# A change to a kernel

A Trainium2 kernel in Tile. Each change is traced through the code before it is run; then its result is given, and at the end why.

## The inputs

From the reference program:

~~~python
D_MODEL = 1024
BATCH = 1
SEQ = 512
DEPTH = 2
GRID_W = 64
CTX_LEN = 256
N_EVEN = (DEPTH + 1) // 2
N_ODD = DEPTH // 2
S5_WIDTH = D_MODEL // 2
S5_GROUP = 16
S5_GROUPS = S5_WIDTH // S5_GROUP
S5_STATE = 64
NA_WIDTH = D_MODEL - S5_WIDTH
NA_HEAD_DIM = 64
NA_HEADS = NA_WIDTH // NA_HEAD_DIM
NA_WIN_R = 8
NA_WIN_C = 16
IN_WIDTH = S5_WIDTH + 3 * NA_WIDTH
MIX_WIDTH = S5_WIDTH + NA_WIDTH
D_FF = 4 * D_MODEL
N_MOD = 6
EPS = 1e-6
NEG_INF = -1e30
kernel_name = 'hybrid_s5_natten_fnet_dit_trunk'
_drawn_inputs = setup_inputs
def setup_inputs(seed: int = 0) -> dict:
    key = jax.random.key(seed)
    ks = jax.random.split(key, 24)
    f32 = jnp.float32
    def nrm(k, shape, std):
        return jax.random.normal(k, shape, f32) * std
    G, P, H = S5_GROUPS, S5_STATE, S5_GROUP
    x = nrm(ks[0], (BATCH, SEQ, D_MODEL), 1.0)
    c = nrm(ks[1], (BATCH, D_MODEL), 1.0)
    ctx = nrm(ks[2], (BATCH, CTX_LEN, D_MODEL), 1.0)
    c_ctx = nrm(ks[3], (D_MODEL,), 1.0)
    w_mod = nrm(ks[4], (DEPTH, D_MODEL, N_MOD * D_MODEL), 0.5 * D_MODEL ** -0.5)
    b_mod = nrm(ks[5], (DEPTH, N_MOD * D_MODEL), 0.02)
    norm_g = 1.0 + nrm(ks[6], (DEPTH, 4, D_MODEL), 0.05)
    w_in = nrm(ks[7], (N_EVEN, D_MODEL, IN_WIDTH), D_MODEL ** -0.5)
    w_out_even = nrm(ks[8], (N_EVEN, MIX_WIDTH, D_MODEL), MIX_WIDTH ** -0.5)
    s5_lam_re = -0.5 + nrm(ks[9], (N_EVEN, 2, G, P), 0.01)
    s5_lam_im = math.pi * jnp.arange(P, dtype=f32) + nrm(ks[10], (N_EVEN, 2, G, P), 0.01)
    s5_log_dt = jax.random.uniform(ks[11], (N_EVEN, 2, G), f32, minval=math.log(1e-3), maxval=math.log(1e-1))
    s5_b_re = nrm(ks[12], (N_EVEN, 2, G, P, H), (2.0 * H) ** -0.5)
    s5_b_im = nrm(ks[13], (N_EVEN, 2, G, P, H), (2.0 * H) ** -0.5)
    s5_c_re = nrm(ks[14], (N_EVEN, 2, G, H, P), (2.0 * P) ** -0.5)
    s5_c_im = nrm(ks[15], (N_EVEN, 2, G, H, P), (2.0 * P) ** -0.5)
    s5_d = nrm(ks[16], (N_EVEN, S5_WIDTH), 1.0)
    s5_w_glu = nrm(ks[17], (N_EVEN, S5_WIDTH, S5_WIDTH), S5_WIDTH ** -0.5)
    na_rpb = nrm(ks[18], (N_EVEN, NA_HEADS, 2 * NA_WIN_R - 1, 2 * NA_WIN_C - 1), 0.1)
    w_fourier = nrm(ks[19], (N_ODD, D_MODEL, D_MODEL), D_MODEL ** -0.5)
    w_ff1 = nrm(ks[20], (DEPTH, D_MODEL, D_FF), D_MODEL ** -0.5)
    w_ff2 = nrm(ks[21], (DEPTH, D_FF, D_MODEL), D_FF ** -0.5)
    return {'x': x, 'c': c, 'ctx': ctx, 'c_ctx': c_ctx, 'w_mod': w_mod, 'b_mod': b_mod, 'norm_g': norm_g,
            'w_in': w_in, 'w_out_even': w_out_even, 's5_lam_re': s5_lam_re, 's5_lam_im': s5_lam_im,
            's5_log_dt': s5_log_dt, 's5_b_re': s5_b_re, 's5_b_im': s5_b_im, 's5_c_re': s5_c_re,
            's5_c_im': s5_c_im, 's5_d': s5_d, 's5_w_glu': s5_w_glu, 'na_rpb': na_rpb,
            'w_fourier': w_fourier, 'w_ff1': w_ff1, 'w_ff2': w_ff2}
def setup_inputs(seed=0):
    import zlib
    import numpy as np
    out = dict(_drawn_inputs(seed))
    spreads = {}
    factors = {'s5_lam_re': 8.0,
     's5_b_re': 3.148,
     's5_b_im': 3.249,
     's5_c_re': 3.163,
     's5_c_im': 3.212,
     'na_rpb': 8.0}
    for name, (base, spread) in spreads.items():
        noise = np.random.default_rng([zlib.crc32(name.encode()), seed]).standard_normal(out[name].shape)
        drawn = base * np.exp(spread * noise) if base else spread * noise
        out[name] = __import__('jax').numpy.asarray(drawn.astype(out[name].dtype))
    for name, factor in factors.items():
        out[name] = (out[name] * factor).astype(out[name].dtype)
    return out
~~~

## The kernel

This version passes the check below. Parts that the changes do not touch are left out, as marked.

~~~python
import math
from contextlib import ExitStack
import concourse.bass as bass
import concourse.tile as tile
from concourse import mybir
F32 = mybir.dt.float32
F32R = mybir.dt.float32r
U32 = mybir.dt.uint32
I32 = mybir.dt.int32
AF = mybir.ActivationFunctionType
ALU = mybir.AluOpType
AX = mybir.AxisListType
PSUM = bass.MemoryType.PSUM
DRAM = bass.MemoryType.DRAM
D = 1024
S = 512
C = 256
FF = 4096
EPS = 1e-6
MULT, ADD, SUB, MAX, MIN = ALU.mult, ALU.add, ALU.subtract, ALU.max, ALU.min
MAGIC = 12582912.0
PI_LO = 3.1415925
TURN = 4294966784.0
# ... lines 24 to 28 left out
class Weights:
    SIZE = 2056
    def __init__(self, nc, raws, pairs):
        self.nc, self.pools = nc, {"wraw": raws, "whi": pairs, "wlo": pairs}
        self.n = {"wraw": 0, "whi": 0, "wlo": 0}
    def _tile(self, dt, tag, n0, n1):
        n = self.n[tag]
        self.n[tag] += 1
        pool = self.pools[tag][n % len(self.pools[tag])]
        t = pool.tile([128, self.SIZE], dt, tag=tag, name=f"{tag}{n}", bufs=self.pools[tag].count(pool))
        return t[:, 0:n0 * n1].rearrange("p (a b) -> p a b", a=n0)
    def raw(self, src, n0, n1):
        t = self._tile(F32, "wraw", n0, n1)
        if src is not None:
            self.nc.sync.dma_start(t, src)
        return t
    def slot(self, n0, n1):
        return self._tile(F32R, "whi", n0, n1), self._tile(F32R, "wlo", n0, n1)
    def split(self, t, n0, n1, pair=None):
        hi, lo = pair or self.slot(n0, n1)
        self.nc.scalar.copy(hi, t)
        self.nc.vector.tensor_tensor(lo, t, hi.bitcast(F32), SUB)
        return hi, lo
    def pair(self, src, n0, n1, pair=None):
        return self.split(self.raw(src, n0, n1), n0, n1, pair)
    def table(self, hi_lo, n0, n1):
        parts = self.slot(n0, n1)
        for t, src in zip(parts, hi_lo):
            self.nc.gpsimd.dma_start(t, src)
        return parts
def interleave(*gens):
    live = list(gens)
    while live:
        for g in list(live):
            for _ in range(g[1]):
                try:
                    next(g[0])
                except StopIteration:
                    live.remove(g)
                    break
def chain(*gens):
    for g in gens:
        yield from g
def trunk(tc, I, out, dump=None):
    nc = tc.nc
    V, A, P, T, SY = nc.vector, nc.scalar, nc.gpsimd, nc.tensor, nc.sync
    es = ExitStack()
    def pool(name, bufs=1, side=None, space=None):
        if space is DRAM:
            return tc.tile_pool(name=name, bufs=bufs, space=space)
        kw = {} if space is None else {"space": space}
        return tc.tile_pool(name=name, bufs=bufs, side=side, reuse_waits="tile", **kw)
    def mm3(ps, lh, ll, rh, rl, start, stop):
        T.matmul(ps, lh, rh, start=start, stop=False)
        T.matmul(ps, lh, rl, start=False, stop=False)
        T.matmul(ps, ll, rh, start=False, stop=stop)
    with es:
        cst = es.enter_context(pool("cst"))
        sml = es.enter_context(pool("sml", bufs=4))
        drp = es.enter_context(pool("drp", space=DRAM))
        wp = es.enter_context(pool("wp", side="right"))
        bigp = es.enter_context(pool("bigp", side="right"))
        ps = es.enter_context(pool("ps", space=PSUM))
        W = Weights(nc, [wp, wp], [wp, wp])
        def ps_mm(nm="mm"):
            return ps.tile([128, 512], F32, tag="mm", name=nm, bufs=6)
        def ps_t(nm="pt"):
            return ps.tile([128, 512], F32, tag="pt", name=nm, bufs=2)
        def big(tag, dt, nm, n=4096):
            return bigp.tile([128, n], dt, tag=tag, name=nm)
        sx = ExitStack()
        s5 = sx.enter_context(pool("s5", side="right"))
        K0 = s5.tile([128, 234], F32, name="K0")
        SY.dma_start(K0, I["cst"])
        cT = K0[:, 0:16].rearrange("p (k c) -> p k c", c=2)
        bm1, bm0, ng = K0[:, 16:24], K0[:, 24:32], K0[:, 32:40]
        lam, ldt, sel = K0[:, 40:168].rearrange("p (c n) -> p c n", c=2), K0[:, 168:232], K0[0:4, 232:234]
        ident = cst.tile([128, 128], F32, name="ident")
        A.dma_start(ident, I["ident"])
        ones = cst.tile([128, 128], F32, name="ones")
        P.memset(ones, 1.0)
        vec = cst.tile([128, 6, 8], F32, name="vec")
        A.dma_start(vec, I["vec"])
        mhalf = cst.tile([128, 1], F32, name="mhalf")
        P.memset(mhalf, -0.5)
        quart = s5.tile([128, 1], I32, name="quart")
        P.memset(quart, 1 << 30)
        nidx = s5.tile([128, 98], I32, name="nidx")
        cs = cst.tile([128, 8, 2], F32, name="cs")
        csr = s5.tile([128, 8, 4], F32R, name="csr")
        A.activation(cs, cT, AF.Tanh, scale=0.5)
# ... lines 120 to 123 left out
        def rstd(src, junk):
            ss = sml.tile([128, 1], F32, tag="ss", name="ss")
            A.activation(junk, src, AF.Square, accum_out=ss)
            ms = sml.tile([128, 1], F32, tag="ms", name="ms")
            P.tensor_scalar(ms, ss, 1.0 / D, EPS, MULT, ADD)
            r = sml.tile([128, 1], F32, tag="rstd", name="rstd")
            P.tensor_tensor(r, ms, mhalf, ALU.pow)
            return r
        def split_to(hi, lo, src):
            A.copy(hi, src)
            V.tensor_tensor(lo, src, hi.bitcast(F32), SUB)
        def gemv_sum(p, layer, slot, bias):
            acc = p.tile([128, D], F32, tag="gacc", name="gacc", bufs=1)
# ... lines 137 to 149 left out
            return acc
        def gemv_row(p, layer, slot, dst, norm, plus):
            acc = yield from gemv_sum(p, layer, slot, True)
            SY.dma_start(dst, I["norm_g"][layer, norm:norm + 1].to_broadcast([128, D]))
            for hf in range(2):
                pg = ps_t("grow")
                cols = slice(hf * 512, hf * 512 + 512)
                T.matmul(pg, ones, acc[:, cols], start=True, stop=True)
                if plus:
                    V.scalar_tensor_tensor(dst[:, cols], pg, 1.0, dst[:, cols], ADD, MULT)
                else:
                    V.tensor_tensor(dst[:, cols], pg, dst[:, cols], MULT)
            yield
        def gemv_cols(p, layer, slot, dst, b, g):
            acc = yield from gemv_sum(p, layer, slot, False)
            pg = ps_t("gcol")
            for k in range(8):
                T.matmul(pg[:, 2 * k:2 * k + 2], acc[:, k * 128:k * 128 + 128], ones[:, 0:2], start=True, stop=True)
            if g is None:
                V.tensor_tensor(dst, pg[:, 0:16:2], vec[:, b], ADD)
            else:
                V.scalar_tensor_tensor(dst, pg[:, 0:16:2], 1.0, vec[:, b], ADD, ADD)
                V.tensor_tensor(dst, dst, vec[:, g], MULT)
            yield
# ... lines 174 to 176 left out
        XY = s5.tile([128, 2, 64, 9], F32, name="XY")
        FK = s5.tile([128, 2, 64, 8], F32, name="FK")
        Fi = s5.tile([128, 32], I32, name="Fi")
        lam8 = s5.tile([128, 32], F32, name="lam8")
        dT = s5.tile([16, 32], F32, name="dT")
        def win(i):
            return W.pair(I["w_in"][0, :, i * 256:(i + 1) * 256].rearrange("(k p) n -> p k n", p=128), 8, 256)
        def proj(dst, wh, wl, xh, xl):
            for k in range(8):
                mm3(dst, wh[:, k], wl[:, k], xh[:, k], xl[:, k], k == 0, k == 7)
# ... lines 187 to 190 left out
        def load_mod(k):
            wm = wmp.tile([128, 8, 2, 128], F32, tag="wm", name="wm")
            for s_, slot in enumerate((1, 0)):
                SY.dma_start(wm[:, :, s_], I["w_mod"][0, :, slot * D + k * 128: slot * D + (k + 1) * 128]
                             .rearrange("(k p) n -> p k n", p=128))
            return wm
        wms = {0: load_mod(0)}
        xt = []
        for t in range(6):
            src = I["xP"][t * 128:(t + 1) * 128] if t < 4 else I["ctx"][(t - 4) * 128:(t - 3) * 128]
            x_ = st1.tile([128, D], F32, name=f"xt{t}")
            (A if t % 2 else SY).dma_start(x_, src)
            xt.append(x_)
        wms[1] = load_mod(1)
        def cmul(dre, dim_, src, bre, bim, t1, t2):
            V.tensor_tensor(t1, src, bre, MULT)
            V.tensor_tensor(t2, src, bim, MULT)
            V.tensor_tensor(dre, t1[:, 0], t2[:, 1], SUB)
            V.tensor_tensor(dim_, t1[:, 1], t2[:, 0], ADD)
        with pool("s5t", side="right") as st:
            def small(nm, n=64):
                return st.tile([128, n], F32, name=nm)
            A.dma_start(dT, I["s5d"])
            A.dma_start(nidx, I["nidx"])
            xs, xn, xp = small("xs"), small("xn"), small("xp")
            def exp_small(dst, src):
                V.tensor_scalar(xs, src, 88.0, -87.0, MIN, MAX)
                V.tensor_scalar(xn, xs, 1.0 / math.log(2.0), MAGIC, MULT, ADD)
                V.tensor_scalar(xn, xn, MAGIC, None, SUB)
                V.scalar_tensor_tensor(xs, xn, -LN2A, xs, MULT, ADD)
                V.scalar_tensor_tensor(xs, xn, -LN2B, xs, MULT, ADD)
                V.tensor_scalar(xp, xs, 1.0 / 5040.0, None, MULT)
                for f in (720.0, 120.0, 24.0, 6.0, 2.0, 1.0):
                    V.scalar_tensor_tensor(xp, xp, 1.0 / f, xs, ADD, MULT)
                V.tensor_scalar(xn, xn, 8388608.0 + 127.0, None, ADD)
                V.tensor_scalar(xn.bitcast(U32), xn.bitcast(U32), 23, None, ALU.logical_shift_left)
                V.scalar_tensor_tensor(dst, xp, 1.0, xn, ADD, MULT)
# ... lines 228 to 255 left out
            pw = st.tile([128, 2, 64, 9], F32, name="pw")
# ... lines 257 to 260 left out
            t1 = st.tile([128, 2, 64, 8], F32, name="ct1")
            t2 = st.tile([128, 2, 64, 8], F32, name="ct2")
# ... lines 263 to 284 left out
            fx = st.tile([128, 2, 64], F32, name="fx")
# ... lines 286 to 293 left out
        su = drp.tile([S, 8, 98], F32, name="su")
        kd = drp.tile([8, 16, 4, 240], F32, name="kd")
        Ac = s5.tile([128, 8, 2], F32, name="Ac")
        Bc = s5.tile([128, 8, 2], F32, name="Bc")
        P.tensor_scalar(bm1, bm1, 1.0, 1.0, MULT, ADD)
        wu = [win(0), win(1)]
        for t in range(6):
            j = zp.tile([128, D], mybir.dt.bfloat16, tag="sq", name="sq", bufs=1)
            V.tensor_scalar(xt[t], xt[t], rstd(xt[t], j), None, MULT)
        pul = [ps_mm("pul") for _ in range(4)]
        def mod_cols(k):
            wm = wms.pop(k)
            wmh = wmp.tile([128, 8, 256], F32R, tag="wmh", name="wmh")
            wml = wmp.tile([128, 8, 256], F32R, tag="wml", name="wml")
# ... lines 308 to 316 left out
            gr = zp.tile([4, 256], F32, tag="gr", name="gr")
# ... lines 318 to 322 left out
        def x_cols(k):
            for i, (hi, lo, t0, n) in enumerate(((lh, ll, 0, 4), (ch, cl, 4, 2))):
                pt = ps_t("ptx")[:, 0:n * 128]
                for j in range(n):
                    T.transpose(pt[:, j * 128:j * 128 + 128], xt[t0 + j][:, k * 128:(k + 1) * 128], ident)
                z = zp.tile([128, 512], F32, tag="z", name="z")[:, 0:n * 128]
                A.activation(hi[:, k], pt, AF.Identity, bias=Bc[:, k, i:i + 1], scale=Ac[:, k, i:i + 1])
                A.activation(z, hi[:, k].bitcast(F32), AF.Identity, bias=Bc[:, k, i:i + 1], scale=-1.0)
                V.scalar_tensor_tensor(lo[:, k], pt, Ac[:, k, i:i + 1], z, MULT, ADD)
# ... lines 332 to 345 left out
        gh = gp.tile([128, 4, S], F32, name="gh")
        qT = gp.tile([128, 4, S], F32, name="qT")
        kT = gp.tile([128, 4, S], F32, name="kT")
        kcT = gp.tile([128, 4, C], F32, name="kcT")
        vl = gp.tile([128, 5, 512], F32, name="vl")
        vc = gp.tile([128, 2, 512], F32, name="vc")
        s5b = sx.enter_context(pool("s5b", side="right"))
        for mt in range(4):
            uT = s5b.tile([128, 8, 98], F32, tag=f"t{1 + mt % 2}", name="uT")
# ... lines 355 to 399 left out
        def s5_params(b):
            g0 = b * 4
            BC = s5b.tile([128, 4, 2, 4, 16], F32, tag="BC", name="BC")
            for hf in range(2):
                SY.dma_start(BC[hf * 64:hf * 64 + 64], I["s5bc"][:, b])
            R = s5b.tile([128, 2, 4, 98], I32, tag="R", name="R", bufs=2)
# ... lines 406 to 410 left out
            Q = s5b.tile([128, 2, 4, 16, 8], F32, tag="Q", name="Q")
            CA = s5b.tile([128, 2, 4, 9, 16], F32, tag="CA", name="CA", bufs=2)
            for d in range(2):
                tmp = s5b.tile([128, 576], F32, tag="qt", name="qt")[:, 0:512].rearrange("p (g h s) -> p g h s", g=4, h=16)
# ... lines 415 to 422 left out
            Qt = s5b.tile([128, 4, 2, 2, 64], F32, tag="Qt", name="Qt", bufs=2)
# ... lines 424 to 429 left out
            for d in range(2):
                tmp = s5b.tile([128, 576], F32, tag="qt", name="qt").rearrange("p (g e h) -> p g e h", g=4, e=9)
# ... lines 432 to 439 left out
            for g2 in range(2):
                kp = ps_t("kp")[0:16].rearrange("p (j d e h) -> p j d e h", j=2, d=2, e=8)
                Kh = s5b.tile([16, 2, 15, 16], F32, tag="Kh", name="Kh")
                dd = s5b.tile([16, 2, 16], F32, tag="dd", name="dd")
# ... lines 444 to 455 left out
            M = s5b.tile([128, 4, 128], F32, tag="M", name="M")
# ... lines 457 to 461 left out
        def s5_scan(b):
# ... lines 463 to 465 left out
            U = s5b.tile([128, 4, 98], F32, tag="U", name="U", bufs=2)
            SY.dma_start(U, su[g0 * 16:g0 * 16 + 64].rearrange("(g h) i j -> (h i) g j", g=4))
            dl = s5b.tile([128, 4, 66], F32, tag="dl", name="dl")
            dc = s5b.tile([128, 4, 32], F32, tag="dc", name="dc")
# ... lines 470 to 478 left out
            t1 = s5b.tile([128, 2, 4, 98], F32, tag="t1", name="t1")
            t2 = s5b.tile([128, 2, 4, 98], F32, tag="t2", name="t2")
# ... lines 481 to 484 left out
            zl = s5b.tile([128, 2, 4, 66], F32, tag="zl", name="zl")
            zc = s5b.tile([128, 2, 4, 32], F32, tag="zc", name="zc")
# ... lines 487 to 490 left out
            def scan(z, dec):
                zf, df = z.rearrange("p c g n -> p c (g n)"), dec.rearrange("p g n -> p (g n)")
                for c in range(2):
                    V.tensor_tensor_scan(zf[0:64, c], df[0:64], zf[0:64, c], 0.0, MULT, ADD)
                    V.tensor_tensor_scan(zf[64:128, c, ::-1], df[64:128, ::-1], zf[64:128, c, ::-1], 0.0, MULT, ADD)
# ... lines 496 to 500 left out
            t1 = s5b.tile([128, 2, 4, 66], F32, tag="t1", name="t1")
            t2 = s5b.tile([128, 2, 4, 66], F32, tag="t2", name="t2")
# ... lines 503 to 505 left out
            St = s5b.tile([128, 2, 4, 64], F32, tag="St", name="St")
# ... lines 507 to 516 left out
            if b % 2 == 0:
                s5_scan.y8 = s5b.tile([64, 8, 128], F32, tag="y8", name="y8")
# ... lines 519 to 529 left out
        def s5_gen():
            for b in range(8):
                yield from s5_scan(b)
                if b + 2 < 8:
                    yield from s5_params(b + 2)
# ... lines 535 to 537 left out
        wd = drp.tile([8, 5, 8, 15, 8], F32, name="wd")
# ... lines 539 to 547 left out
        wp2 = es.enter_context(pool("wp2", side="right"))
        W.pools["whi"] = W.pools["wlo"] = W.pools["wraw"] = [wp, wp, wp2]
        rowp = es.enter_context(pool("rowp", side="right"))
        def row(tag, nm):
            return rowp.tile([128, D], F32, tag=tag, name=nm)
        G1 = row("ra", "G1")
        A2, B2, A4, B4 = (rowp.tile([128, 8], F32, name=n) for n in ("A2", "B2", "A4", "B4"))
        mixx = ExitStack()
        mixp = mixx.enter_context(pool("mixp", side="right"))
        mh = mixp.tile([128, 8, S], F32R, name="mh")
        ml = mixp.tile([128, 8, S], F32R, name="ml")
        nab = mx.enter_context(pool("nab"))
        RM = big("acc", F32, "RM")
# ... lines 561 to 579 left out
        def na_gen():
# ... lines 581 to 592 left out
            def scores(i):
# ... lines 594 to 596 left out
                if h == 0:
                    sums[ct] = sml.tile([128, 8], F32, tag="sm", name="sm")
# ... lines 599 to 604 left out
                nm = sml.tile([128, 1], F32, tag="nm", name="nm")
                V.tensor_reduce(nm, sc[:, 0:w], AX.X, MAX, negate=True)
                A.activation(pes[i % 3][:, 0:w], sc[:, 0:w], AF.Exp, bias=nm, accum_out=sums[ct][:, h:h + 1])
            def turn(i):
                pt = ps_t("ptp").rearrange("p (j n) -> p j n", j=4)
                for j, (o, _, _) in enumerate(cts[i // 8][3]):
                    T.transpose(pt[:, j], pes[i % 3][:, o:o + 128], ident)
                A.copy(pTs[i % 2], pt)
            def values(i):
                ct, h = divmod(i, 8)
                if h == 0:
                    outs[ct] = ps_mm("po").rearrange("p (h d) -> p h d", h=8)
                for j, (_, kn, vv) in enumerate(cts[ct][3]):
                    T.matmul(outs[ct][:, h], pTs[i % 2][0:kn, j], vv[:, h * 64:h * 64 + 64], start=(j == 0), stop=(j == 3))
                if h == 7:
                    rs = sml.tile([128, 8], F32, tag="rs", name="rs")
                    V.reciprocal(rs, sums[ct])
                    V.tensor_tensor(ots.rearrange("p (h d) -> p h d", h=8), outs[ct],
                                    rs[:, :, None].to_broadcast([128, 8, 64]), MULT)
            def to_mix(ct):
                pt = ps_t("pto").rearrange("p (j n) -> p j n", j=4)
                for j in range(4):
                    T.transpose(pt[:, j], ots[:, j * 128:j * 128 + 128], ident)
                split_to(mh[:, 4:8, ct * 128:ct * 128 + 128], ml[:, 4:8, ct * 128:ct * 128 + 128], pt)
# ... lines 629 to 638 left out
        def glu_gen():
            gHL = big("acc", F32R, "gHL").rearrange("p (c k n) -> p c k n", c=2, k=4)
            gH, gL = gHL[:, 0], gHL[:, 1]
            for k in range(4):
                e1 = nab.tile([128, 512], F32, tag="e1", name="e1")
# ... lines 644 to 655 left out
            for m in range(4):
                pz = ps_mm("pz")
                for k in range(4):
                    mm3(pz, wh[:, k, m * 128:m * 128 + 128], wl[:, k, m * 128:m * 128 + 128], gH[:, k], gL[:, k],
                        k == 0, k == 3)
                tz = nab.tile([128, 512], F32, tag="e1", name="tz")
                A.activation(tz, pz, AF.Tanh)
                V.scalar_tensor_tensor(tz, tz, 1.0, gh[:, m], ADD, MULT)
                split_to(mh[:, m], ml[:, m], tz)
                yield
        def wout(i, pair=None):
            hf, kk = divmod(i, 2)
            return W.pair(I["w_out"][kk * 512:kk * 512 + 512, hf * 512:hf * 512 + 512]
                          .rearrange("(k p) n -> p k n", p=128), 4, 512, pair)
        wo = {}
        def side_gen():
            yield from gemv_row(nab, 0, 2, G1, 1, False)
            yield from gemv_cols(nab, 0, 4, A2, 0, 4)
            yield from gemv_cols(nab, 0, 3, B2, 1, None)
            for i in range(3):
                wo[i] = wout(i)
                yield
# ... lines 678 to 683 left out
        h = hp.tile([128, 4, D], F32, name="h")
        wkp = es.enter_context(pool("wkp"))
        def wide(nm):
            return wkp.tile([128, D], F32, tag="rt", name=nm, bufs=3)
        def residual(t, src, G):
            junk = wkp.tile([128, 512], F32, tag="z", name="sq", bufs=2).bitcast(mybir.dt.bfloat16)
            V.scalar_tensor_tensor(src, src, rstd(src, junk), G, MULT, MULT)
            V.tensor_tensor(h[:, t], h[:, t], src, ADD)
        def normed(t):
            m = wide("m")
            V.tensor_scalar(m, h[:, t], rstd(h[:, t], m), None, MULT)
            return m
        def halves(t):
            return t.rearrange("p (c n) -> p c n", c=2)[:, :, 0:2048].rearrange("p c (k n) -> p c k n", k=8)
        def to_cols(i, ns, Ac, Bc, hi, lo):
            for k0 in range(0, 8, 2):
                pt = ps_t("ptn").rearrange("p (j n) -> p j n", j=2)
                for j in range(2):
                    k = k0 + j
                    for t in range(2):
                        T.transpose(pt[:, j, t * 128:t * 128 + 128], ns[2 * i + t][:, k * 128:(k + 1) * 128], ident)
                for j in range(2):
                    k = k0 + j
                    a, b = Ac[:, k:k + 1], Bc[:, k:k + 1]
                    z = wkp.tile([128, 512], F32, tag="z", name="z", bufs=2)[:, 0:256]
                    if j:
                        V.tensor_scalar(z, pt[:, j], a, b, MULT, ADD)
                        split_to(hi[:, i, k], lo[:, i, k], z)
                    else:
                        A.activation(hi[:, i, k], pt[:, j], AF.Identity, bias=b, scale=a)
                        A.activation(z, hi[:, i, k].bitcast(F32), AF.Identity, bias=b, scale=-1.0)
                        V.scalar_tensor_tensor(lo[:, i, k], pt[:, j], a, z, MULT, ADD)
        def acc_tile(name):
            return big("acc", F32, name).rearrange("p (t d) -> p t d", t=4)
        acts = None
        def act_tile(nm):
            return acts.tile([128, 514], F32R, tag="ah", name=nm + "h", bufs=6), \
                acts.tile([128, 514], F32R, tag="al", name=nm + "l", bufs=6)
        def small_tile(dt, nm):
            return acts.tile([128, 512], dt, tag="rl", name=nm, bufs=2)
        def load1(layer, c):
            return W.pair(I["w_ff1"][layer, :, c * 256:(c + 1) * 256].rearrange("(k p) n -> p k n", p=128), 8, 256)
        def load2(layer, p_, hf):
            return W.pair(I["w_ff2"][layer, p_ * 512:(p_ + 1) * 512, hf * 512:(hf + 1) * 512]
                          .rearrange("(k p) n -> p k n", p=128), 4, 512)
        om = acc_tile("om")
        f0 = [big(t, F32R, "f0" + t, 4104) for t in ("fh", "fl")]
        wox = ExitStack()
        woe = wox.enter_context(pool("woe"))
        wo[3] = wout(3, [woe.tile([128, 4, 512], F32R, name=n) for n in ("woh", "wol")])
        def wout_mm(t, hf):
            pt = ps_mm("po")
            for k in range(8):
                wh, wl = wo[2 * hf + k // 4]
                tk = slice(t * 128, t * 128 + 128)
                mm3(pt, mh[:, k, tk], ml[:, k, tk], wh[:, k % 4], wl[:, k % 4], k == 0, k == 7)
            A.copy(om[:, t, hf * 512:hf * 512 + 512], pt)
        fh, fl = halves(f0[0]), halves(f0[1])
        ns = {}
        w1 = {}
# ... lines 744 to 757 left out
        rw = es.enter_context(pool("rw"))
        A1r = rw.tile([128, D], F32, name="A1r")
        G2 = rw.tile([128, D], F32, tag="rb", name="G2")
        G3 = row("ra", "G3")
        if dump:
            dump("h0a", h)
        def mlp(layer, fh, fl, w1, G, late, extra, done, tail):
            acc = acc_tile("facc")
            act = {}
            def ff1(f, half=None):
# ... lines 768 to 780 left out
                ah, al = act[f]
                rl = small_tile(F32, "rl")[:, 0:n1 - n0]
                A.activation(rl, pf, AF.Relu)
                A.activation(ah[:, n0:n1], rl, AF.Square)
                V.tensor_tensor(rl, rl, rl, MULT)
                V.tensor_tensor(al[:, n0:n1], rl, ah[:, n0:n1].bitcast(F32), SUB)
            def ff2(p_):
                ws = [load2(layer, p_, hf) for hf in range(2)]
# ... lines 789 to 792 left out
                for hf, t in order:
                    pt = ps_t("pff") if p_ == 7 and t else ps_mm("pff")
                    for j in range(4):
                        ah, al = act[p_ * 4 + j]
                        tk = slice(t * 128, t * 128 + 128)
                        mm3(pt, ah[:, tk], al[:, tk], ws[hf][0][:, j], ws[hf][1][:, j], j == 0, j == 3)
                    dst = acc[:, t, hf * 512:hf * 512 + 512]
                    if p_ == 0:
                        A.copy(dst, pt)
                    else:
                        V.tensor_tensor(dst, dst, pt, ADD)
                    if p_ == 7 and hf == 1:
                        residual(t, acc[:, t], G)
                        done(t)
# ... lines 807 to 820 left out
                        ff1(4 * p_ + 5 + f)
            for _ in extra:
                pass
        hd = drp.tile([S, D], F32, name="hd")
        hr = drp.tile([255, D], F32, name="hr")
        hv = hd.rearrange("(r c i) d -> c r i d", c=8, i=8)
        alt = rw.tile([1, 258], F32R, name="alt")
        zero = rw.tile([1, 512], F32R, name="zero")
        x256 = rw.tile([128, 2, 4], F32R, name="x256")
        Bq = rw.tile([128, 5], F32, name="Bq")
        fo = {}
        def tables():
            al = wkp.tile([128, 512], F32, tag="z", name="al", bufs=2)[0:1, 0:258]
            SY.dma_start(al, I["alt"])
            A.copy(alt, al)
            zf = wkp.tile([128, 512], F32, tag="z", name="zf", bufs=2)[0:1]
            P.memset(zf, 0.0)
            A.copy(zero, zf)
            fo["S"] = W.table([I["tabS"][c].rearrange("(k p) n -> p k n", p=128) for c in range(2)], 4, 514)
            fo["f"] = [big(t, F32R, "f1" + t, 4104) for t in ("fh", "fl")]
        def fold_cols(E, m):
            V.tensor_tensor(E[:, 1:512], m[:, 1:512], m[:, 1023:512:-1], ADD)
        def fold_again(E, m):
            for i, op in ((1, SUB), (0, ADD)):
                V.tensor_tensor(m[:, i * 256 + 1:i * 256 + 256], E[:, 1:256], E[:, 511:256:-1], op)
                V.tensor_tensor(m[:, i * 256:i * 256 + 1], m[:, 0:1], m[:, 512:513], op)
        def gemv_fold(p):
            acc = yield from gemv_sum(p, 1, 0, True)
            E = wide("Eb")
            fold_cols(E, acc)
            fold_again(E, acc)
            pg = ps_t("gfold")
            for e in range(4):
                T.matmul(pg[:, 2 * e:2 * e + 2], acc[:, e * 128:e * 128 + 128], ones[:, 0:2],
                         start=True, stop=True)
            A.activation(Bq[:, 0:4], pg[:, 0:8:2], AF.Copy, scale=math.sqrt(512.0))
            T.matmul(pg[0:1, 8:10], E[:, 256:257], ones[:, 0:2], start=True, stop=True)
            A.activation(Bq[0:1, 4:5], pg[0:1, 8:9], AF.Copy, scale=math.sqrt(512.0))
            yield
        def fold(t):
            for b in range(2):
                SY.dma_start(hv[2 * t + b], h[b * 64:b * 64 + 64, t])
            m = wide("m")
            V.scalar_tensor_tensor(m, h[:, t], rstd(h[:, t], m), A1r, MULT, MULT)
            eo = wide("eo").rearrange("p (c n) -> p c n", c=2)
            fold_cols(eo[:, 0], m)
            V.tensor_tensor(eo[:, 1, 1:512], m[:, 1:512], m[:, 1023:512:-1], SUB)
            fold_again(eo[:, 0], m)
            for i, op in ((2, ADD), (3, SUB)):
                V.tensor_tensor(m[:, i * 256 + 1:i * 256 + 256], eo[:, 1, 1:256], eo[:, 1, 511:256:-1], op)
            A.copy(m[:, 512:513], eo[:, 1, 256:257])
            P.memset(m[:, 768:769], 0.0)
            split_to(x256[:, 0, t:t + 1], x256[:, 1, t:t + 1], eo[:, 0, 256:257])
            cw = slice(t * 1024, t * 1024 + 1024)
            split_to(fo["f"][0][:, cw], fo["f"][1][:, cw], m)
        def stage1(t):
            Th, Tl = fo["S"]
            if t == 0:
                fo["P"] = [ps_mm("pst") for _ in range(5)]
                for p_ in fo["P"]:
                    T.matmul(p_, zero[:, 0:128], zero, start=True, stop=False)
            ps4, nq = fo["P"][0:4], fo["P"][4]
            def tr(dst, l, c0, c1):
                T.matmul(dst, l[0], Th[:, t, c0:c1], start=False, stop=False)
                T.matmul(dst, l[0], Tl[:, t, c0:c1], start=False, stop=False)
                T.matmul(dst, l[1], Th[:, t, c0:c1], start=False, stop=False)
            for e in range(8):
                l = [f[:, t * 1024 + e * 128:t * 1024 + e * 128 + 128] for f in fo["f"]]
                tr(ps4[e // 2][:, (e % 2) * 256:(e % 2) * 256 + 256], l, *((2, 258) if e < 4 else (258, 514)))
                if e < 4:
                    tr(nq[:, 264 + 2 * e:266 + 2 * e], l, 0, 2)
            tr(nq[0:1, 0:258], [x256[:, c, t:t + 1] for c in range(2)], 0, 258)
            if t == 3:
                for p_ in fo["P"]:
                    T.matmul(p_, zero[:, 0:128], zero, start=False, stop=True)
        def done0(t):
            if t > 1:
                stage1(t - 2)
            if t:
                fold(t - 1)
        mlp(0, fh, fl, w1, G2, lambda: to_cols(1, ns, A2, B2, fh, fl), chain(
            gemv_row(rw, 0, 5, G2, 3, False), gemv_row(rw, 1, 1, A1r, 0, True), gemv_fold(rw),
            gemv_row(rw, 1, 2, G3, 1, False), gemv_cols(rw, 1, 4, A4, 2, 5), gemv_cols(rw, 1, 3, B4, 3, None)),
            done0, tables)
        if dump:
            dump("h0b", h)
        fold(3)
        SY.dma_start(hr.rearrange("t (o d) -> o t d", o=2), hd[257:512].rearrange("t (o d) -> o t d", o=2)[:, ::-1])
        stage1(2)
        stage1(3)
        WF = I["w_fourier"]
        wq = {}
        def stack3(src, o, hs, ls):
            n = src.shape[1]
            f = wkp.tile([128, 512], F32, tag="z", name="s3", bufs=2)
            P.memset(f[0:65], 0.0)
            rh = small_tile(F32R, "rh")[0:1, 0:n]
            A.copy(rh, src)
            for r in hs:
                A.copy(f[r:r + 1, 0:n], rh.bitcast(F32))
            for r in ls:
                V.tensor_tensor(f[r:r + 1, 0:n], src, rh.bitcast(F32), SUB)
            A.copy(o, f[0:65, 0:n])
        def mapw(q, pair=None):
            cols = slice(q * 256, q * 256 + 256)
            t = W.raw(None, 8, 256)
            wr, wv = t[:, 0:4], t[:, 4:8]
            for o in range(2):
                SY.dma_start(wr[:, 2 * o:2 * o + 2], WF[o:512:2, cols].rearrange("(k p) n -> p k n", p=128))
            SY.dma_start(wv[1:128, 0], I["wfr"][1:255:2, cols])
            SY.dma_start(wv[:, 1], I["wfr"][255:511:2, cols])
            SY.dma_start(wv[:, 2:4], I["wfr"][0:511:2, cols].rearrange("(k p) n -> p k n", p=128))
            P.memset(wv[0:1, 0], 0.0)
            hi, lo = pair or W.slot(8, 256)
            ws = wide("ws").rearrange("p (k n) -> p k n", k=4)
            V.tensor_tensor(ws, wr, wv, ADD)
            split_to(hi[:, 0:4], lo[:, 0:4], ws)
            V.tensor_tensor(wr, wr, wv, SUB)
            P.memset(wr[0:1, 0], 0.0)
            split_to(hi[:, 4:8], lo[:, 4:8], wr)
            w5 = small_tile(F32, "w5")[0:1, 0:256]
            SY.dma_start(w5, WF[512:513, cols])
            wn = rw.tile([65, 256], F32R, tag="wn", name="wn", bufs=4)
            stack3(w5, wn, (0, 64), (32,))
            wq[q] = hi, lo, wn
        fo["D"] = W.table([I["tabD"][c].rearrange("(k p) n -> p k n", p=128) for c in range(2)], 2, 1026)
        mapw(0)
        ps4, nq = fo["P"][0:4], fo["P"][4]
        PE_ = [f[:, 0:1032].rearrange("p (e n) -> p e n", e=4) for f in fo["f"]]
        PS_ = [f[:, 1032:2056].rearrange("p (e n) -> p e n", e=4) for f in fo["f"]]
        for i in range(2):
            pe = ps4[i].rearrange("p (e n) -> p e n", e=2)
            V.tensor_tensor(pe[:, :, 0], pe[:, :, 0], Bq[:, 2 * i:2 * i + 2], ADD)
            split_to(PE_[0][:, 2 * i:2 * i + 2, 2:258], PE_[1][:, 2 * i:2 * i + 2, 2:258], pe)
        split_to(PE_[0][:, :, 0:2], PE_[1][:, :, 0:2], nq[:, 264:272].rearrange("p (e n) -> p e n", e=4))
        V.tensor_tensor(nq[0:1, 2:3], nq[0:1, 2:3], Bq[0:1, 4:5], ADD)
        p2 = [a[0:1, 0:258] for a in act_tile("p2")]
        split_to(p2[0], p2[1], nq[0:1, 0:258])
        for i in range(2):
            split_to(PS_[0][:, 2 * i:2 * i + 2], PS_[1][:, 2 * i:2 * i + 2],
                     ps4[2 + i].rearrange("p (e n) -> p e n", e=2))
        mapw(1, [f[:, 2056:4104].rearrange("p (k n) -> p k n", k=8) for f in fo["f"]])
        Th, Tl = fo["D"]
        def feat(dst, X, e0, c0, n, row):
            for k in range(2):
                mm3(dst, Th[:, k, c0:c0 + n], Tl[:, k, c0:c0 + n], X[0][:, e0 + k], X[1][:, e0 + k],
                    k == 0, k == 1 and not row)
            if row:
                T.matmul(dst, alt[:, c0:c0 + n], p2[0], start=False, stop=False)
                T.matmul(dst, alt[:, c0:c0 + n], p2[1], start=False, stop=True)
        AB = []
        for m_ in range(4):
            ah, al = act_tile("ab")
            even, c = m_ < 2, (m_ % 2) * 128
            pa = ps_mm("pa")[:, 0:258]
            feat(pa, PE_, 0 if even else 2, c if even else 258 + c, 128, even)
            split_to(ah[:, 0:258], al[:, 0:258], pa)
            pa = ps_mm("pa")[:, 0:256]
            feat(pa, PS_, 2 if even else 0, (770 if even else 514) + c, 128, False)
            split_to(ah[:, 258:514], al[:, 258:514], pa)
            AB.append((ah, al))
        pn = ps_mm("pn")[0:1, 0:258]
        feat(pn, PE_, 0, 256, 1, True)
        ny = rw.tile([65, 258], F32R, name="ny")
        stack3(pn, ny, (0, 32), (64,))
        mapw(2)
        mapw(3)
        SY.dma_start(h[:, 0], hd[0:128])
        SY.dma_start(h[0:1, 1], hd[256:257])
        SY.dma_start(h[1:128, 1], hr[0:127])
        SY.dma_start(h[:, 2], hd[128:256])
        SY.dma_start(h[:, 3], hr[127:255])
        oa = acc_tile("oa")
        def stage3(q, j):
            hi, lo, wn = wq[q]
            cols = slice(q * 256, q * 256 + 256)
            ka = slice(2 + j * 128, 130 + j * 128)
            kb = slice(258 + j * 128, 386 + j * 128)
            def cospart(dst, ks):
                for m_ in range(4):
                    mm3(dst, AB[m_][0][:, ks], AB[m_][1][:, ks], hi[:, m_], lo[:, m_], m_ == 0, False)
                T.matmul(dst, ny[:, ks], wn, start=False, stop=True)
            pq = ps_mm("pq")
            for m_ in range(4):
                mm3(pq[:, 0:256], AB[m_][0][:, kb], AB[m_][1][:, kb], hi[:, 4 + m_], lo[:, 4 + m_], m_ == 0, m_ == 3)
            qs = wkp.tile([128, 512], F32, tag="z", name="qs", bufs=2)[:, 0:256]
            A.copy(qs, pq[:, 0:256])
            pp = ps_mm("pp")
            cospart(pp[:, 0:256], ka)
            V.scalar_tensor_tensor(oa[:, 2 * j, cols], qs, -1.0, pp[:, 0:256], MULT, ADD)
            V.tensor_tensor(oa[:, 2 * j + 1, cols], qs, pp[:, 0:256], ADD)
            if j == 0:
                p2 = ps_mm("p2")[0:2, 0:256]
                cospart(p2, slice(0, 2))
                A.copy(oa[0:1, 1, cols], p2[0:1])
        fh, fl = halves(fo["f"][0]), halves(fo["f"][1])
        ns, w1 = {}, {}
        for q in range(4):
            stage3(q, 0)
        for q in range(4):
            stage3(q, 1)
            if q == 0:
# ... lines 1023 to 1027 left out
        residual(2, oa[:, 2], G3)
        to_cols(0, ns, A4, B4, fh, fl)
        residual(3, oa[:, 3], G3)
        for t in range(2, 4):
# ... lines 1032 to 1034 left out
        def put(t):
            SY.dma_start(out[t * 128:t * 128 + 128], h[:, t])
        G4 = rw.tile([128, D], F32, tag="rb", name="G4")
        mlp(1, fh, fl, w1, G4, lambda: to_cols(1, ns, A4, B4, fh, fl), gemv_row(rw, 1, 5, G4, 3, False), put, lambda: None)
def prepare(i):
    import numpy as np
# ... lines 1041 to 1047 left out
    a["w_in"] = f(i["w_in"])
    a["ident"] = np.eye(128, dtype=np.float32)
    k0 = np.zeros((128, 234), np.float32)
    k0[:, 0:16] = np.stack([i["c"][0], i["c_ctx"]], -1).reshape(8, 128, 2).transpose(1, 0, 2).reshape(128, 16)
    k0[:, 16:24] = i["b_mod"][0, D:2 * D].reshape(8, 128).T
    k0[:, 24:32] = i["b_mod"][0, 0:D].reshape(8, 128).T
    k0[:, 32:40] = i["norm_g"][0, 0].reshape(8, 128).T
    k0[:, 40:104] = np.tile(i["s5_lam_re"][0].reshape(64, 64).T, (2, 1))
    k0[:, 104:168] = np.tile(i["s5_lam_im"][0].reshape(64, 64).T, (2, 1))
    k0[:, 168:232] = i["s5_log_dt"][0].reshape(1, 64)
    k0[0:4, 232:234] = np.tile(np.eye(2), (2, 1))
    a["cst"] = k0
    vec = [i["b_mod"][l, sl * D:(sl + 1) * D] for l, sl in ((0, 4), (0, 3), (1, 4), (1, 3))]
    vec += [i["norm_g"][0, 2], i["norm_g"][1, 2]]
    a["vec"] = f(np.stack(vec).reshape(6, 8, 128).transpose(2, 0, 1))
    bc = np.stack([i["s5_b_re"][0], i["s5_b_im"][0],
                   i["s5_c_re"][0].transpose(0, 1, 3, 2), i["s5_c_im"][0].transpose(0, 1, 3, 2)])
    a["s5bc"] = f(bc.reshape(4, 2, 8, 4, 64, 16).transpose(4, 2, 0, 1, 3, 5))
# ... lines 1066 to 1072 left out
    ck = (8 * (np.arange(4)[:, None, None] - 1) + np.arange(8)[None, None]) + np.zeros((4, 8, 8), int)
    mk = np.zeros((128, 3, 256), np.float32)
    for v, ct in enumerate((0, 1, 3)):
        q, k = cq.reshape(-1, 1) + 16 * ct, ck.reshape(1, -1) + 16 * ct
        c0 = np.clip(q - 8, 0, 48)
        mk[:, v] = np.where((k >= c0) & (k < c0 + 16), 0.0, -1e30)
    a["mask"] = mk.reshape(128, 3, 4, 64)
    a["w_glu"] = f(i["s5_w_glu"][0])
    a["w_out"] = f(i["w_out_even"][0])
    d, i2 = np.arange(256), np.arange(257)
    def two_parts(t):
        t = t.astype(np.float32)
        m, e = np.frexp(t)
        hi = np.ldexp(np.rint(m * 4096.0) / 4096.0, e).astype(np.float32)
        return np.stack([hi, t - hi])
    def angle(p, q, n):
        return 2 * np.pi * ((p[:, None] * q[None]) % n) / n
    even, odd = 2 * np.arange(256), 2 * np.arange(256) + 1
    td = np.zeros((256, 1026))
    td[:, 0:257] = np.cos(angle(d, 2 * i2, 1024))
    td[:, 258:514] = np.cos(angle(d, odd, 1024))
    td[:, 514:770] = np.sin(angle(np.where(d == 0, 256, d), odd, 1024))
    td[:, 770:1026] = np.sin(angle(d, even, 1024))
    a["tabD"] = two_parts(td / 32.0)
    t = np.arange(512).reshape(8, 8, 8).transpose(1, 0, 2).reshape(-1)
    ts = np.zeros((512, 514))
    ts[:, 0] = np.cos(np.pi * t)
    ts[:, 2:258] = np.cos(angle(t, d, 512))
    ts[:, 258:514] = np.sin(angle(t, d, 512))
    a["tabS"] = two_parts(ts / np.sqrt(512.0))
    al = np.zeros((1, 258), np.float32)
    al[0, 0:257] = (1.0 - 2.0 * (i2 % 2)) / 32.0
    a["alt"] = al
    a["wfr"] = f(i["w_fourier"][0][:512:-1])
    a["w_fourier"] = f(i["w_fourier"][0])
    a["w_ff1"] = f(i["w_ff1"])
    a["w_ff2"] = f(i["w_ff2"])
    a["s5d"] = f(i["s5_d"][0].reshape(32, 16).T)
    return a
def kernel(**inputs):
    import numpy as np
    import concourse.bacc as bacc
    from concourse.bass_utils import run_bass_kernel_spmd
    arrays = prepare({k: np.asarray(v) for k, v in inputs.items()})
    nc = bacc.Bacc("TRN2", target_bir_lowering=False, num_devices=1)
    aps = {k: nc.dram_tensor(k, v.shape, mybir.dt.from_np(v.dtype), kind="ExternalInput").ap()
           for k, v in arrays.items()}
    out = nc.dram_tensor("out", (S, D), F32, kind="ExternalOutput").ap()
    with tile.TileContext(nc, schedule_with_timeline_sim=True) as tc:
        trunk(tc, aps, out)
    r = run_bass_kernel_spmd(nc, [arrays], core_ids=[0])
    o = r.results[0]["out"]
    res = np.empty((1, S, D), np.float32)
    res[0, 0:128] = o[0:128]
    res[0, 256] = o[128]
    res[0, 385:512] = o[129:256][::-1]
    res[0, 128:256] = o[256:384]
    res[0, 257:385] = o[384:512][::-1]
    return res
~~~

## The check

Each version is built for the chip and then run in the instruction-level simulator with its race detector on. The run must end, and the outputs must be finite and agree with the reference within bounds. A version can fail by a data race, a semaphore race, a deadlock, NaN or inf, wrong values, a read of memory that it has not written, or a refusal by the build. The simulator fills memory that was never written with NaN and refuses most reads of bytes that still belong to an earlier tile. Tile gives a tile its slot at its first write; tiles of one tag take their slots in the order in which the code first writes them, while other ready work may be reordered; a deadlock over slots is found when the kernel is built.

## Change 1, to the kernel above

~~~diff
--- before.py
+++ after.py
@@ -51,11 +51,6 @@
         return hi, lo
     def pair(self, src, n0, n1, pair=None):
         return self.split(self.raw(src, n0, n1), n0, n1, pair)
-    def table(self, hi_lo, n0, n1):
-        parts = self.slot(n0, n1)
-        for t, src in zip(parts, hi_lo):
-            self.nc.gpsimd.dma_start(t, src)
-        return parts
 def interleave(*gens):
     live = list(gens)
     while live:
@@ -695,6 +690,8 @@
             return m
         def halves(t):
             return t.rearrange("p (c n) -> p c n", c=2)[:, :, 0:2048].rearrange("p c (k n) -> p c k n", k=8)
+        def halves_(t):
+            return [t[:, c * 2052:c * 2052 + 2048] for c in range(2)]
         def to_cols(i, ns, Ac, Bc, hi, lo):
             for k0 in range(0, 8, 2):
                 pt = ps_t("ptn").rearrange("p (j n) -> p j n", j=2)
@@ -824,20 +821,15 @@
         hd = drp.tile([S, D], F32, name="hd")
         hr = drp.tile([255, D], F32, name="hr")
         hv = hd.rearrange("(r c i) d -> c r i d", c=8, i=8)
-        alt = rw.tile([1, 258], F32R, name="alt")
-        zero = rw.tile([1, 512], F32R, name="zero")
-        x256 = rw.tile([128, 2, 4], F32R, name="x256")
+        alt = rw.tile([1, 258], F32, name="alt")
+        zero = rw.tile([1, 512], F32, name="zero")
+        x256 = rw.tile([128, 4], F32, name="x256")
         Bq = rw.tile([128, 5], F32, name="Bq")
         fo = {}
         def tables():
-            al = wkp.tile([128, 512], F32, tag="z", name="al", bufs=2)[0:1, 0:258]
-            SY.dma_start(al, I["alt"])
-            A.copy(alt, al)
-            zf = wkp.tile([128, 512], F32, tag="z", name="zf", bufs=2)[0:1]
-            P.memset(zf, 0.0)
-            A.copy(zero, zf)
-            fo["S"] = W.table([I["tabS"][c].rearrange("(k p) n -> p k n", p=128) for c in range(2)], 4, 514)
-            fo["f"] = [big(t, F32R, "f1" + t, 4104) for t in ("fh", "fl")]
+            SY.dma_start(alt, I["alt"])
+            P.memset(zero, 0.0)
+            fo["S"] = W.raw(I["tabS"].rearrange("(k p) n -> p k n", p=128), 4, 514)
         def fold_cols(E, m):
             V.tensor_tensor(E[:, 1:512], m[:, 1:512], m[:, 1023:512:-1], ADD)
         def fold_again(E, m):
@@ -870,26 +862,23 @@
                 V.tensor_tensor(m[:, i * 256 + 1:i * 256 + 256], eo[:, 1, 1:256], eo[:, 1, 511:256:-1], op)
             A.copy(m[:, 512:513], eo[:, 1, 256:257])
             P.memset(m[:, 768:769], 0.0)
-            split_to(x256[:, 0, t:t + 1], x256[:, 1, t:t + 1], eo[:, 0, 256:257])
-            cw = slice(t * 1024, t * 1024 + 1024)
-            split_to(fo["f"][0][:, cw], fo["f"][1][:, cw], m)
+            A.copy(x256[:, t:t + 1], eo[:, 0, 256:257])
+            fo[t] = m
         def stage1(t):
-            Th, Tl = fo["S"]
+            TS, m = fo["S"], fo.pop(t)
             if t == 0:
                 fo["P"] = [ps_mm("pst") for _ in range(5)]
                 for p_ in fo["P"]:
                     T.matmul(p_, zero[:, 0:128], zero, start=True, stop=False)
             ps4, nq = fo["P"][0:4], fo["P"][4]
             def tr(dst, l, c0, c1):
-                T.matmul(dst, l[0], Th[:, t, c0:c1], start=False, stop=False)
-                T.matmul(dst, l[0], Tl[:, t, c0:c1], start=False, stop=False)
-                T.matmul(dst, l[1], Th[:, t, c0:c1], start=False, stop=False)
+                T.matmul(dst, l, TS[:, t, c0:c1], start=False, stop=False)
             for e in range(8):
-                l = [f[:, t * 1024 + e * 128:t * 1024 + e * 128 + 128] for f in fo["f"]]
+                l = m[:, e * 128:e * 128 + 128]
                 tr(ps4[e // 2][:, (e % 2) * 256:(e % 2) * 256 + 256], l, *((2, 258) if e < 4 else (258, 514)))
                 if e < 4:
                     tr(nq[:, 264 + 2 * e:266 + 2 * e], l, 0, 2)
-            tr(nq[0:1, 0:258], [x256[:, c, t:t + 1] for c in range(2)], 0, 258)
+            tr(nq[0:1, 0:258], x256[:, t:t + 1], 0, 258)
             if t == 3:
                 for p_ in fo["P"]:
                     T.matmul(p_, zero[:, 0:128], zero, start=False, stop=True)
@@ -943,31 +932,28 @@
             wn = rw.tile([65, 256], F32R, tag="wn", name="wn", bufs=4)
             stack3(w5, wn, (0, 64), (32,))
             wq[q] = hi, lo, wn
-        fo["D"] = W.table([I["tabD"][c].rearrange("(k p) n -> p k n", p=128) for c in range(2)], 2, 1026)
-        mapw(0)
+        TD = W.raw(I["tabD"].rearrange("(k p) n -> p k n", p=128), 2, 1026)
+        mapw(0, [t.rearrange("p (k n) -> p k n", k=8) for t in halves_(big("fl", F32R, "w0", 4104))])
         ps4, nq = fo["P"][0:4], fo["P"][4]
-        PE_ = [f[:, 0:1032].rearrange("p (e n) -> p e n", e=4) for f in fo["f"]]
-        PS_ = [f[:, 1032:2056].rearrange("p (e n) -> p e n", e=4) for f in fo["f"]]
+        Pq = big("fh", F32, "Pq", 4104)
+        PE_ = Pq[:, 0:1032].rearrange("p (e n) -> p e n", e=4)
+        PS_ = Pq[:, 1032:2056].rearrange("p (e n) -> p e n", e=4)
         for i in range(2):
             pe = ps4[i].rearrange("p (e n) -> p e n", e=2)
             V.tensor_tensor(pe[:, :, 0], pe[:, :, 0], Bq[:, 2 * i:2 * i + 2], ADD)
-            split_to(PE_[0][:, 2 * i:2 * i + 2, 2:258], PE_[1][:, 2 * i:2 * i + 2, 2:258], pe)
-        split_to(PE_[0][:, :, 0:2], PE_[1][:, :, 0:2], nq[:, 264:272].rearrange("p (e n) -> p e n", e=4))
+            A.copy(PE_[:, 2 * i:2 * i + 2, 2:258], pe)
+        V.tensor_copy(PE_[:, :, 0:2], nq[:, 264:272].rearrange("p (e n) -> p e n", e=4))
         V.tensor_tensor(nq[0:1, 2:3], nq[0:1, 2:3], Bq[0:1, 4:5], ADD)
-        p2 = [a[0:1, 0:258] for a in act_tile("p2")]
-        split_to(p2[0], p2[1], nq[0:1, 0:258])
+        p2 = wkp.tile([128, 512], F32, tag="z", name="p2", bufs=2)[0:1, 0:258]
+        V.tensor_copy(p2, nq[0:1, 0:258])
         for i in range(2):
-            split_to(PS_[0][:, 2 * i:2 * i + 2], PS_[1][:, 2 * i:2 * i + 2],
-                     ps4[2 + i].rearrange("p (e n) -> p e n", e=2))
-        mapw(1, [f[:, 2056:4104].rearrange("p (k n) -> p k n", k=8) for f in fo["f"]])
-        Th, Tl = fo["D"]
+            A.copy(PS_[:, 2 * i:2 * i + 2], ps4[2 + i].rearrange("p (e n) -> p e n", e=2))
+        mapw(1)
         def feat(dst, X, e0, c0, n, row):
             for k in range(2):
-                mm3(dst, Th[:, k, c0:c0 + n], Tl[:, k, c0:c0 + n], X[0][:, e0 + k], X[1][:, e0 + k],
-                    k == 0, k == 1 and not row)
+                T.matmul(dst, TD[:, k, c0:c0 + n], X[:, e0 + k], start=(k == 0), stop=(k == 1 and not row))
             if row:
-                T.matmul(dst, alt[:, c0:c0 + n], p2[0], start=False, stop=False)
-                T.matmul(dst, alt[:, c0:c0 + n], p2[1], start=False, stop=True)
+                T.matmul(dst, alt[:, c0:c0 + n], p2, start=False, stop=True)
         AB = []
         for m_ in range(4):
             ah, al = act_tile("ab")
@@ -1013,7 +999,7 @@
                 p2 = ps_mm("p2")[0:2, 0:256]
                 cospart(p2, slice(0, 2))
                 A.copy(oa[0:1, 1, cols], p2[0:1])
-        fh, fl = halves(fo["f"][0]), halves(fo["f"][1])
+        fh, fl = (halves(big(t, F32R, "f1" + t, 4104)) for t in ("fh", "fl"))
         ns, w1 = {}, {}
         for q in range(4):
             stage3(q, 0)
@@ -1080,11 +1066,6 @@
     a["w_glu"] = f(i["s5_w_glu"][0])
     a["w_out"] = f(i["w_out_even"][0])
     d, i2 = np.arange(256), np.arange(257)
-    def two_parts(t):
-        t = t.astype(np.float32)
-        m, e = np.frexp(t)
-        hi = np.ldexp(np.rint(m * 4096.0) / 4096.0, e).astype(np.float32)
-        return np.stack([hi, t - hi])
     def angle(p, q, n):
         return 2 * np.pi * ((p[:, None] * q[None]) % n) / n
     even, odd = 2 * np.arange(256), 2 * np.arange(256) + 1
@@ -1093,13 +1074,13 @@
     td[:, 258:514] = np.cos(angle(d, odd, 1024))
     td[:, 514:770] = np.sin(angle(np.where(d == 0, 256, d), odd, 1024))
     td[:, 770:1026] = np.sin(angle(d, even, 1024))
-    a["tabD"] = two_parts(td / 32.0)
+    a["tabD"] = (td / 32.0).astype(np.float32)
     t = np.arange(512).reshape(8, 8, 8).transpose(1, 0, 2).reshape(-1)
     ts = np.zeros((512, 514))
     ts[:, 0] = np.cos(np.pi * t)
     ts[:, 2:258] = np.cos(angle(t, d, 512))
     ts[:, 258:514] = np.sin(angle(t, d, 512))
-    a["tabS"] = two_parts(ts / np.sqrt(512.0))
+    a["tabS"] = (ts / np.sqrt(512.0)).astype(np.float32)
     al = np.zeros((1, 258), np.float32)
     al[0, 0:257] = (1.0 - 2.0 * (i2 % 2)) / 32.0
     a["alt"] = al
~~~

### Trace

1. The hunks, in order.
 - `Weights.table` is removed, and with it two gpsimd loads per call into a `whi`/`wlo` pair.
 - `halves_` is added. It returns two slices of 2048 columns at 0 and 2052.
 - `alt` and `zero` become F32, and `x256` becomes F32 [128, 4].
 - `tables()` loads `alt` directly, memsets `zero`, and puts tabS in a `wraw` tile. `fo["f"]` is no longer created.
 - `fold` keeps `m` (tag "rt", 3 bufs) in `fo[t]`. `stage1` pops it and issues one fp32 matmul where there were three.
 - tabD becomes `TD` in `wraw`. `mapw(0)` writes into big "fl", and `Pq` takes big "fh".
 - `p2` moves from tags "ah"/"al" to wkp tag "z". `mapw(1)` uses `W.slot`, and `feat` uses single matmuls.
 - The layer 1 `fh, fl` are fresh big tiles.
 - `prepare` drops `two_parts`, so tabS is 512x514 and tabD is 256x1026.

2. Shapes of the tables. `W.raw(I["tabS"].rearrange("(k p) n -> p k n", p=128), 4, 514)` gives k=4, and 4*514 = 2056, exactly `SIZE`. tabD gives k=2, and 2*1026 = 2052. Both DMAs are F32 into F32, and `raw` issues them on `nc.sync`. The old leading index `[c]` over the two parts is gone from both call sites. The shapes agree.

3. Is every byte that `stage1` now reads from `m` written? `fold_again(eo[:, 0], m)` writes 257:512 and 256 (i=1), then 1:256 and 0 (i=0). The loop for i=2,3 writes 513:768 and 769:1024. `A.copy(m[:, 512:513], ...)` and `P.memset(m[:, 768:769], 0.0)` fill the two gaps. All 1024 columns are therefore written, and the slices e*128 up to 896:1024 are covered. `x256[:, t:t+1]` comes from `eo[:, 0, 256:257]`, inside the 1:512 written by `fold_cols`.

4. Does keeping `m` alive lock the three "rt" slots? The order from `done0` is: t=1 fold(0); t=2 stage1(0), fold(1); t=3 stage1(1), fold(2); then fold(3), stage1(2), stage1(3). In strict rotation:
 - m0=s0, eo0=s1, m1=s2.
 - eo1=s0, after stage1(0), which is earlier in the code.
 - m2=s1, after eo0. eo2=s2, after stage1(1), also earlier.
 - m3=s0, after eo1.
 - eo3=s1, which still holds m2, whose readers in stage1(2) come later in the code.

 The last case needs following. stage1(2) reads m2, TS, `x256[:, 2:3]` and the open PSUM banks. The eight plus four matmuls that read m2 need nothing of fold(3), and fold(3) puts nothing on TensorE. They can issue while eo3 waits. The x256 matmul does not read m2, so it does not hold s1. With allocation from free slots, eo2's slot serves eo3 and no wait arises. Neither case forms a cycle.

5. Other "rt" users. "Eb" in `gemv_fold` and "ws" in `mapw` are transient. The `ns[2]` and `ns[3]` tiles of layer 0 are read by `late`, whose place is in left-out lines of mlp. The printed lines show no "rt" tile that needs a later "rt" tile before its own release.

6. The `wraw` residence of TS. The pools are `[wp, wp, wp2]`, so three raw tiles. TS lives from `tables()` to stage1(3). Could a raw needed before stage1(3) want its slot? That needs a third later raw on which ff2(7) depends. The call of `tail` and the raw use of gemv_sum are left out. `load2` takes one raw and one pair each, so the old `table` pair stood under the same rotation for the load2 weights. A raw for `extra` written after the last ff2 could wait for stage1(3) without stage1(3) needing it. Nothing printed closes a cycle, but this remains the open place.

7. TD and the mapw raws. The order is TD, mapw(0), mapw(1), then the feats, then mapw(2). In rotation mapw(2) takes TD's slot after the last `feat(pn, ...)`, which is earlier in the code and depends on no mapw. Pairs: mapw(1), (2), (3) take three. A layer 1 load then waits for mapw(1)'s pair, whose last readers are stage3(1,1), and stage3 does not read layer 1 weights. No cycle appears.

8. The big tiles. Tag "fl": f0fl, w0, f1fl. Tag "fh": f0fh, Pq, f1fh. w0 waits for the ff1 reads of layer 0. f1fl is first written by `to_cols(0, ns, A4, B4, fh, fl)`, after the stage3 loops, so after w0's last reader stage3(0,1). Pq's last reader is the pn feat. `halves_` ends at 2052+2048 = 4100, inside 4104, and each slice is 8*256, which matches mapw's `hi[:, 0:4]` and `hi[:, 4:8]`. The dtype is F32R as before.

9. `p2` under tag "z" with two slots: mapw(0)'s s3, p2, mapw(1)'s s3, then ny's s3. In rotation the last waits for p2's readers, of which pn's feat is the final one, and pn is itself its source. mapw(2)'s s3 follows. The inner `p2` in stage3 is a local name and does not touch the one that `feat` closes over.

10. PE_ and PS_ in Pq. PE_ is 4*258 = 1032 columns; `A.copy` fills 2:258 for all four e, and `V.tensor_copy` fills 0:2 from `nq[:, 264:272]`. PS_ is 1032:2056, filled by two copies of two e each. Both engines may read PSUM, as the Trainium skill's page on PSUM states, and the destinations are fp32 SBUF.

11. Accumulation flags. `zero` opens each of the five banks over 128 partitions and 512 columns, and every `tr` uses start=False, so sums add. The Trainium skill's PSUM page gives this clear-then-accumulate rule per bank and quadrant. In `feat`, k=0 starts; with a row, the alt matmul stops, and without one k=1 stops. Outputs of 258 and 512 columns fit one bank.

12. Operand types: TS with m and x256; zero with zero; TD with Pq; alt with p2. All pairs are F32 on both sides, a form already used by `T.matmul(pg, ones, acc[:, cols], ...)`. The single-column stationary operands `x256[:, t:t+1]` and `TD[:, k, 256:257]` give one output partition. Dropping the hi/lo split removes only an approximation: one fp32 product stands for hi*hi + hi*lo + lo*hi. The table scalings 1/32 and 1/sqrt(512) are unchanged, and so is the `Bq` scale.

13. Space. x256 shrinks, the other tags keep their sizes, and no new tag appears. `fo["f"]` and `fo["D"]` have no printed reader left.

14. Forecast. No certain fault was found. The riskiest new access is the held `m2` against eo3; it closes because `T.matmul(dst, l, TS[:, t, c0:c1], ...)` in stage1(2) needs nothing from fold(3). The remaining doubt is the raw slot of TS beside left-out lines of mlp. A pass is the likelier result, with a slot deadlock the first alternative.

Verdict before the run: it passes the check (chance of passing: 82 in 100).

### Result

The version passed the check.

## Why change 1 passed

A near version deadlocked:

~~~text
DeadlockException: Deadlock detected!
Tile wraw89_7548 (needed by I-7549, InstDMACopy from kernel.py::43) is waiting for a slot of tag 'wraw' of pool 'wp2' (bufs=1); all of that tag's slots are held by wraw86_6770.
Tile whi47_6777 (needed by I-6781, InstTensorCopy from kernel.py::128) is waiting for a slot of tag 'whi' of pool 'wp2' (bufs=1); all of that tag's slots are held by whi44_6619.
Tile whi48_7023 (needed by I-7025, InstTensorCopy from kernel.py::49) is waiting for a slot of tag 'whi' of pool 'wp' (bufs=2); all of that tag's slots are held by whi45_6658, whi46_6749.
[cut]
~~~

From that version to this one:

~~~diff
--- before.py
+++ after.py
@@ -691,4 +691,6 @@
         def halves(t):
             return t.rearrange("p (c n) -> p c n", c=2)[:, :, 0:2048].rearrange("p c (k n) -> p c k n", k=8)
+        def halves_(t):
+            return [t[:, c * 2052:c * 2052 + 2048] for c in range(2)]
         def to_cols(i, ns, Ac, Bc, hi, lo):
             for k0 in range(0, 8, 2):
@@ -932,5 +934,5 @@
             wq[q] = hi, lo, wn
         TD = W.raw(I["tabD"].rearrange("(k p) n -> p k n", p=128), 2, 1026)
-        mapw(0)
+        mapw(0, [t.rearrange("p (k n) -> p k n", k=8) for t in halves_(big("fl", F32R, "w0", 4104))])
         ps4, nq = fo["P"][0:4], fo["P"][4]
         Pq = big("fh", F32, "Pq", 4104)
~~~

Four weight sets must be alive together. `stage3(q, 0)` runs for q = 0 to 3 before any `stage3(q, 1)`, and both read `hi, lo, wn = wq[q]`. But `[wp, wp, wp2]` holds only three `whi`/`wlo` pairs. The line that keeps this right is `mapw(0, [... halves_(big("fl", F32R, "w0", 4104))])`: w0 lies in big tag "fl", so `W.slot` serves only `mapw(1)`, `mapw(2)` and `mapw(3)`. The next "fl" tile is first written by `to_cols(0, ns, A4, B4, fh, fl)`, after w0's last reader.

The near version had plain `mapw(0)`, hence four pairs. Its message shows whi47, wanted by the copy in `split_to`, waiting for whi44 in wp2 (47 and 44 are both 2 mod 3). Likely these are `mapw(3)` and `mapw(0)`. whi44 is freed only after `stage3(0, 1)`, whose "mm" tiles come after those of `stage3(3, 0)`, which needs whi47. The waits of whi48 and wraw89 likely follow from that one.

The rule comes from the code and the message: a tag's live tiles may not exceed its slots. The starting kernel was protected by `mapw(1, [f[:, 2056:4104]...])`, which kept one set out of the pairs.

On a chip. No chip run of this version is shown, and a pass in the simulator leaves that open.

The trace in hindsight. The forecast was right. Step 7 comes nearest: "mapw(1), (2), (3) take three", which matches three slots, and step 8 follows w0 to `stage3(0,1)`. Neither says that a fourth pair would close a cycle, and the last step ranks `m2` against eo3 as the riskiest place instead.

One sentence is too wide: the last of step 5, that the printed lines show no "rt" tile that needs a later "rt" tile before its own release. In `fold`, `m` needs the later `eo` of the same call before `stage1` can read and release it; step 4's order of the slots covers that pair. Recounted: 4*514 = 2056, 2*1026 = 2052, 2052 + 2048 = 4100 within 4104, 4*258 = 1032, and columns 0 to 1023 of `m` all written.

Step 6 rested on left-out lines of mlp and gemv_sum. The pass settles its doubt over the TS slot, and step 4's over eo3, for this build.

To carry over. When weight sets are read in two passes over all of them, count the sets alive together against the tag's slots, and check that any set moved to another buffer is last read before that buffer's next tile is first written.
